# A change to a kernel

A Trainium2 kernel in raw Bass. Each change is traced through the code before it is run; then its result is given, and at the end why.

## The inputs

From the reference program:

~~~python
D_MODEL = 1024
BATCH = 1
SEQ = 256
DEPTH = 2
N_MIXERS = 2
N_SB_LAYERS = (DEPTH + 1) // 2
N_MLA_LAYERS = DEPTH // 2
Q_BLOCK = 128
EPS = 1e-6
SB_HEADS = 16
SB_HEAD_DIM = D_MODEL // SB_HEADS
MLA_HEADS = 16
MLA_Q_LORA = 256
MLA_KV_LORA = 128
MLA_NOPE_DIM = 64
MLA_ROPE_DIM = 32
MLA_V_DIM = 64
ROPE_THETA = 10000.0
D_FF = 2816
FFN_RESIDUAL_WEIGHT = 0.5
N_NORMS_PER_LAYER = 6
N_A_LAYERS = DEPTH // 2
N_B_LAYERS = DEPTH - N_A_LAYERS
M_HEADS = 4
M_DV = D_MODEL // M_HEADS
M_DK = M_DV // 2
M_CHUNK = 64
GATE_CAP = 15.0
M_QK_W = M_HEADS * M_DK
M_V_W = M_HEADS * M_DV
M_IN_COLS = 2 * M_QK_W + 2 * M_V_W + 2 * M_HEADS
M_SPLITS = [M_QK_W, 2 * M_QK_W, 2 * M_QK_W + M_V_W, 2 * M_QK_W + 2 * M_V_W, 2 * M_QK_W + 2 * M_V_W + M_HEADS]
A_HEAD_DIM = 64
A_Q_HEADS = D_MODEL // A_HEAD_DIM
A_KV_HEADS = 4
A_GROUP = A_Q_HEADS // A_KV_HEADS
WINDOW = 128
ROPE_DIM = A_HEAD_DIM // 4
ROPE_THETA_2 = 500000.0
D_FF_2 = 4 * D_MODEL
PLE_DIM = 256
LN_EPS = 1e-5
def setup_inputs(seed=0):
    out = dict(first_inputs(seed))
    for name, value in second_inputs(seed + 1).items():
        if name != "x":
            out[name + "_2"] = value
    return out
def setup_inputs(seed=0):
    import zlib
    import numpy as np
    out = dict(_drawn_inputs(seed))
    spreads = {}
    factors = {'a_b_igate_2': 64.0,
     'a_head_norm_g_2': 36.907,
     'kv_b_2': 8.0,
     'b_b_q_2': 50.167,
     'b_sinks_2': 8.0,
     'b_b_o_2': 4.262,
     'ple_b_gate_2': 8.0}
    for name, (base, spread) in spreads.items():
        noise = np.random.default_rng([zlib.crc32(name.encode()), seed]).standard_normal(out[name].shape)
        drawn = base * np.exp(spread * noise) if base else spread * noise
        out[name] = __import__('jax').numpy.asarray(drawn.astype(out[name].dtype))
    for name, factor in factors.items():
        out[name] = (out[name] * factor).astype(out[name].dtype)
    return out
~~~

## The kernel

This version passes the check below. Parts that the changes do not touch are left out, as marked.

~~~python
from contextlib import ExitStack
import numpy as np
import concourse.bass as bass
from concourse import mybir
F32 = mybir.dt.float32
F32R = mybir.dt.float32r
I32 = mybir.dt.int32
ALU = mybir.AluOpType
ACT = mybir.ActivationFunctionType
AX = mybir.AxisListType
P = 128
S = 256
T = S // P
D = 1024
KD = D // P
BANK = 512
RAW = 2
RING = 4
UNIT = 2048
GW = 256
# ... lines 21 to 23 left out
MG = FF2 // GW
EPS = 1e-6
LN_EPS = 1e-5
HEADS = 16
HD = 64
PAIRS = HEADS // 2
QB = 3 * P
NG = 12 * KD + 3
Q_LORA, KV_LORA, ROPE, NOPE = 256, 128, 32, 64
MLA_IN = Q_LORA + KV_LORA + ROPE
# ... lines 34 to 37 left out
M_DK = 128
# ... lines 39 to 47 left out
VECTORS_USED = {"ffn": 1, "sb": 1, "mla": 1, "mlstm": 3, "swa": 5, "mlp": 2, "ple": 1}
STAGES = ["ffn", "sb", "ffn", "ffn", "mla", "ffn", "mlstm", "mlp", "ple", "swa", "mlp", "ple"]
class Chain:
    def __init__(self, eng, sem):
        self.eng, self.sem, self.n = eng, sem, 0
    def link(self, ins):
        self.n += 1
        ins.then_inc(self.sem, 1)
        self.eng.wait_ge(self.sem, self.n)
    def count(self, ins):
        self.n += 1
        ins.then_inc(self.sem, 1)
def inverse_frequencies(theta, width):
    return (np.float32(theta) ** (-(np.arange(0, width, 2, dtype=np.float32) / np.float32(width)))).astype(np.float32)
def build(nc, a, out):
    ctx = ExitStack()
    with ctx:
        def sb(name, shape, dt=F32):
            return ctx.enter_context(nc.sbuf_tensor(name, shape, dt))
        def sem(name):
            return ctx.enter_context(nc.semaphore(name))
        x = sb("x_rows", [P, T, D])
        xn = sb("scratch_rows", [P, T, D])
        xT = sb("turned_halves", [P, 2, KD, S], F32R)
        xTh, xTl = xT[:, 0], xT[:, 1]
        raw = sb("weights_raw", [P, RAW, UNIT])
        whi = sb("weights_high", [P, RING, UNIT], F32R)
        wlo = sb("weights_low", [P, RING, UNIT], F32R)
# ... lines 76 to 78 left out
        vec = sb("row_vectors", [P, 3, D])
# ... lines 80 to 83 left out
        eps = sb("eps", [P, 3])
        stat = sb("stat", [P, 64])
        with nc.sbuf_tensor("work_front", [P, 9216], F32), nc.sbuf_tensor("softplus_halves", [P, 2, 4, QB], F32R) as halves, \
                nc.sbuf_tensor("exact_masks", [P, 4, P], F32R) as sb_masks:
# ... lines 88 to 107 left out
        acc = ctx.enter_context(nc.psum_tensor("acc", [P, T, D], F32))
        wk = ctx.enter_context(nc.psum_tensor("wk", [P, 4, BANK], F32))
        landed = [sem(f"unit_landed_{s}") for s in range(RAW + 1)]
        high_ready = sem("unit_high_ready")
        first_landed = sem("first_half_landed")
        first_high = sem("first_half_high")
        first_low = sem("first_half_low")
        unit_ready = sem("unit_ready")
        unit_done = sem("unit_done")
# ... lines 117 to 121 left out
        gains_kept = sem("gains_kept")
        vec_loaded = [sem(f"vec_loaded_{s}") for s in range(3)]
        ident_ready = sem("ident_ready")
        std_ready = sem("root_mean_square_ready")
# ... lines 126 to 131 stand in the diff
        half_sum = sem("first_half_mean")
        half_result = sem("result_first_half_ready")
        x_half = sem("x_first_half_ready")
# ... lines 135 to 138 left out
        turned_high = sem("turned_high_ready")
        turned_kept = sem("turned_kept")
# ... lines 141 to 143 left out
        hidden_made = sem("hidden_made")
# ... lines 145 to 147 left out
        dve_chain = sem("dve_chain")
# ... lines 149 to 153 left out
        pos_turned = sem("positions_turned")
# ... lines 155 to 209 left out
        def slot(tensor, u, k):
            return ring(tensor, u).rearrange("p (k n) -> p k n", k=k)
        NARROW = {}
        for name, U, _ in plan:
# ... lines 214 to 217 left out
        def part(tensor, u):
            if u not in NARROW:
                return ring(tensor, u)
            k, n = NARROW[u]
            return slot(tensor, u, k)[:, :, 0:n]
# ... lines 223 to 227 left out
        for name in STAGES:
            HALF_AT.append(HALF_AT[-1] + {"ffn": T, "mlp": T, "ple": 0}.get(name, 1))
            X_HALF_AT.append(X_HALF_AT[-1] + (0 if name == "ple" else T))
        def half_done(s, U, t):
            if t and STAGES[s - 1] not in ("ffn", "mlp"):
                return unit_done, U - 1
            return half_result, HALF_AT[s - 1] + t + 1
        def whole_done(s, U, t):
# ... lines 236 to 241 stand in the diff
            return U + (r if r < 2 else 2 * r - 2)
        def mlp_down_unit(U, r):
# ... lines 244 to 295 left out
        mla_s = {n: sem("mla_" + n) for n in ATT + ("in_ready", "q_rows", "v_first", "k_copied", "squares", "c_scaled", "c_read",
                                                    "c_rows", "cq_turned", "ckv_turned", "cq_high", "ckv_high", "cq_kept",
                                                    "ckv_kept")}
# ... lines 299 to 524 left out
        def _(pe):
            def wait_unit(u):
                pe.wait_ge(unit_ready, u + 1)
            def product(dst, left, right, first, last):
                (lh, ll), (rh, rl) = left, right
                nc.tensor.matmul(dst, lh, rh, start=first, stop=False)
                nc.tensor.matmul(dst, lh, rl, start=False, stop=False)
                return nc.tensor.matmul(dst, ll, rh, start=False, stop=last)
# ... lines 533 to 542 left out
            def turn(m, src, ready, t, scaled=False, first_half=None):
# ... lines 544 to 547 left out
                for k in range(KD):
                    if first_half is not None and k == KD // 2:
                        pe.wait_ge(*ready(t))
                    dst = wk[:, k // 2, t * S + (k % 2) * P:t * S + (k % 2 + 1) * P]
# ... lines 552 to 559 left out
            def wait_turned(b, t, of_rows):
                if fresh[t] is not None:
                    pe.wait_ge(of_rows, KD * fresh[t] + 4 * t + b + 1)
                if mix_fresh[0] is not None:
                    pe.wait_ge(mix_kept, KD // 2 * mix_fresh[0] + b + 1)
            def pair_rows(dst, b, t, weights, k0):
                r = slice(t * P, (t + 1) * P)
                wait_turned(b, t, turned_high)
                for k in (2 * b, 2 * b + 1):
                    wh, wl = weights(k - k0)
                    nc.tensor.matmul(dst, xTh[:, k, r], wh, start=k == 0, stop=False)
                    nc.tensor.matmul(dst, xTh[:, k, r], wl, start=False, stop=False)
                wait_turned(b, t, turned_kept)
                for k in (2 * b, 2 * b + 1):
                    mm = nc.tensor.matmul(dst, xTl[:, k, r], weights(k - k0)[0], start=False, stop=k == KD - 1)
                if b == KD // 2 - 1:
                    fresh[t] = mix_fresh[0] = None
                return mm
            def half_up(u, h, bank):
                wh, wl = slot(whi, u, 8), slot(wlo, u, 8)
# ... lines 580 to 588 left out
            def joined_half(u, h, bank):
                wh, wl = slot(whi, u, 8), slot(wlo, u, 8)
                c = slice(h * P, (h + 1) * P)
                both = wk[:, bank + h, :]
                for k in range(KD):
                    nc.tensor.matmul(both.rearrange("p (c s) -> p c s", c=2), wh[:, k, c], xT[:, :, k, :], start=k == 0, stop=False,
                                     skip_group_check=True)
                for k in range(KD):
                    mm = nc.tensor.matmul(both[:, 0:S], wl[:, k, c], xTh[:, k, :], start=False, stop=k == KD - 1,
                                          skip_group_check=True)
                return mm
            def group_joined(u, bank):
# ... lines 601 to 626 stand in the diff
                        mm = nc.tensor.transpose(dst[:, k * S + t * P:k * S + (t + 1) * P], rows(k, t), ident[:, :])
                mm.then_inc(hidden_turned, 1)
            def down_tile(u, b, t, first, last):
                wh, wl = slot(whi, u, 2), slot(wlo, u, 2)
                r = slice(t * P, (t + 1) * P)
                for k, c in ((0, 0), (1, 0), (0, 1), (1, 1)) if last else ((0, 0), (0, 1), (1, 0), (1, 1)):
                    n = slice(c * BANK, (c + 1) * BANK)
# ... lines 634 to 656 left out
            def row_tile(u, dst, k0, t, n):
                wh, wl = slot(whi, u, 4), slot(wlo, u, 4)
# ... lines 659 to 669 stand in the diff
                                if t == 0:
                                    wait_unit(u + h)
                                mm = row_tile(u + h, dst(t, c), 4 * h, t, n)
                                if t == T - 1:
                                    mm.then_inc(unit_done, 1)
                            if t == 0:
                                mm.then_inc(result, 1)
                    else:
                        for h in range(2):
                            wait_unit(u + h)
                            for t in range(T):
                                mm = row_tile(u + h, dst(t, c), 4 * h, t, n)
                            mm.then_inc(unit_done, 1)
            def out_product(U, name, o):
# ... lines 684 to 694 left out
                for t in range(T):
                    for c in range(2):
# ... lines 697 to 701 left out
                        elif c == 0:
                            mm.then_inc(half_result, 1)
                    if t == 0:
                        mm.then_inc(result, 1)
            def ffn(U, H, turn_second, between):
# ... lines 707 to 713 stand in the diff
                group_joined(U + 3, 2)
                down(0)
                for r in range(2, FG):
# ... lines 717 to 719 left out
                    pe.wait_ge(hidden_made, H + r)
                    if r < FG - 1:
                        group_joined(up, 2)
                        down(r - 1)
                    else:
# ... lines 725 to 731 stand in the diff
                for r in range(2):
                    turn_hidden(turned_hidden(2, r), lambda k, t: hid[:, t, r * GW + k * P:r * GW + (k + 1) * P])
                joined_half(U + 2, 1, 0).then_inc(unit_done, 1)
                for r in range(2, MG):
                    if r == 3:
                        pe.wait_ge(hidden_ready, H + 2)
                    if r > 3:
                        pe.wait_ge(hidden_made, H + r - 1)
# ... lines 740 to 746 left out
                pe.wait_ge(hidden_made, H + MG - 1)
# ... lines 748 to 753 left out
            def sb_stage(U, turn_second):
                row_product(U, lambda t, c: acc[:, t, c * BANK:(c + 1) * BANK], turn_second=turn_second)
                def group(n, half):
# ... lines 757 to 760 left out
                    wh, wl = slot(whi, U + 4 + n, 8), slot(wlo, U + 4 + n, 8)
# ... lines 762 to 767 left out
                def out_tile(u, c, k0, t):
                    wait_unit(u)
                    wh, wl = slot(whi, u, 4), slot(wlo, u, 4)
# ... lines 771 to 899 left out
            def mla_stage(U, turn_second):
                def turn_cq(t):
                    pe.wait_ge(mla_s["c_scaled"], t + 1)
                    if t:
                        pe.wait_ge(mla_s["cq_kept"], 2)
# ... lines 905 to 908 left out
                def turn_ckv(t):
# ... lines 910 to 912 left out
                    nc.tensor.transpose(wk[:, 1, t * P:(t + 1) * P], xn[:, t, 2 * P:3 * P], ident[:, :])
                    nc.tensor.transpose(wk[0:MLA_W, 1, S + t * P:S + (t + 1) * P], xn[:, t, 3 * P:3 * P + MLA_W],
                                        ident[:, :]).then_inc(mla_s["ckv_turned"], 1)
                def q_tile(u, t, dsts):
# ... lines 917 to 947 stand in the diff
                pe.wait_ge(mla_s["ckv_kept"], 4)
                u = U + 4
                wait_unit(u)
                wh, wl = whi[:, u % RING, :], wlo[:, u % RING, :]
# ... lines 952 to 959 left out
                def v_tile(t):
                    wh, wl = slot(whi, u, HEADS), slot(wlo, u, HEADS)
# ... lines 962 to 992 left out
            def mlstm_stage(U, turn_second, o):
# ... lines 994 to 996 left out
                wh, wl = slot(whi, u, 8), slot(wlo, u, 8)
# ... lines 998 to 1054 left out
                turn_half("mlstm", 0)
                pe.wait_ge(ml["v_kept"], 2)
                outputs(2)
# ... lines 1058 to 1064 stand in the diff
                    return row_tile(U + 4 + h, acc[:, t, BANK:D], 4 * h, t, BANK)
                wait_unit(U + 4)
                second_half(0, 0)
# ... lines 1068 to 1082 left out
                def scores(p):
# ... lines 1084 to 1091 left out
                    for s, q, kk in heads:
                        nc.tensor.matmul(s[:, P:QB], q[:, P:S], kk, start=True, stop=True,
                                         skip_group_check=True).then_inc(swa_s["scores_ready"], 1)
                def turn_late():
                    pe.wait_ge(swa_s["roped"], 2)
                    for b in range(2):
                        for e in range(2):
                            for t in range(T):
                                at = BANK + e * S + t * P
                                mm = nc.tensor.transpose(acc[:, b, at:at + P], swa_pairs[:, t, 4 + 2 * b + e, :], ident[:, :])
# ... lines 1102 to 1108 stand in the diff
                for t in range(T):
                    r = slice(t * P, (t + 1) * P)
                    if t:
                        pe.wait_ge(ple_s["biased"], T * n + 1)
                    for c in range(2):
                        for k in range(2):
                            q = slice(c * BANK, (c + 1) * BANK)
                            dst = acc[:, 0, q] if t else wk[:, c, :]
# ... lines 1117 to 1127 left out
            for s, (name, U, n) in enumerate(plan):
                scaled = name in ("ffn", "sb", "mla")
# ... lines 1130 to 1132 left out
                def turn_second(turn_rows=turn_rows, s=s):
                    if s == 0:
                        pe.wait_ge(pos_made, 1)
                        nc.tensor.transpose(acc[:, 1, BANK:BANK + 4], pos_rows[:, :], ident[0:4, 0:4]).then_inc(pos_turned, 1)
                    turn_rows(1)
# ... lines 1138 to 1165 left out
        def _(act):
# ... lines 1167 to 1174 left out
            def split_to(u):
                while next_unit[0] < min(u, TOTAL):
                    split(next_unit[0])
                    next_unit[0] += 1
# ... lines 1179 to 1184 left out
            def square_halves(t, src, waits, at, scale):
# ... lines 1186 to 1196 left out
                A(stat[:, at + 2:at + 3], stat[:, at:at + 1], ACT.Sqrt, scale=scale / D,
                  bias=stat[:, 40 + at:41 + at]).then_inc(std_ready, 1)
            def keep_turned(m, gain, t, pairs=range(KD // 2)):
                r = slice(t * P, (t + 1) * P)
                for b in pairs:
                    act.wait_ge(turned, KD * m + 4 * t + b + 1)
                    if gain is None:
                        A(xTh[:, 2 * b:2 * b + 2, r], wk[:, b, t * S:(t + 1) * S].rearrange("p (k s) -> p k s", k=2),
                          ACT.Copy).then_inc(turned_high, 1)
                    else:
                        for k in (2 * b, 2 * b + 1):
                            ins = A(xTh[:, k, r], wk[:, b, t * S + (k % 2) * P:t * S + (k % 2 + 1) * P], ACT.Copy,
                                    scale=gain[:, k:k + 1])
                        ins.then_inc(turned_high, 1)
            def keep_mixed(name, o, pairs):
                for b in pairs:
                    act.wait_ge(mix_turned, KD // 2 * o + b + 1)
                    A(xTh[:, 2 * b:2 * b + 2, :].rearrange("p k s -> p (k s)"), mix_bank(name, b),
                      ACT.Copy).then_inc(mix_high, 1)
            def enter_first(m, gain):
# ... lines 1217 to 1219 left out
                A(slot(whi, 0, 8)[:, 0:4, :], slot(raw, 0, 8)[:, 0:4, :], ACT.Copy).then_inc(first_high, 1)
# ... lines 1221 to 1223 left out
                A(slot(whi, 0, 8)[:, 4:8, :], slot(raw, 0, 8)[:, 4:8, :], ACT.Copy).then_inc(high_ready, 1)
# ... lines 1225 to 1231 left out
            def leave_rms(s, half, U, m, gain, scaled):
# ... lines 1233 to 1240 left out
                else:
                    keep_turned(m, gain, 0)
                result_square(1)
                if scaled:
                    keep_turned(m, gain, 0)
# ... lines 1246 to 1251 stand in the diff
                    act.wait_ge(var_ready, T * norms + t + 1)
                    A(stat[:, 2 + t:3 + t], stat[:, 11 + 2 * t:12 + 2 * t], ACT.Sqrt,
                      bias=eps[:, 2:3]).then_inc(dev_ready, 1)
                    if t == 0:
                        keep_turned(m, None, 0)
                        split_to(U + 3)
                keep_turned(m, None, 1)
            def leave_ple(n, U, m):
                act.preload_act_table_set("sigmoid_and_others")
                for t in range(T):
                    act.wait_ge(ple_s["biased"], T * n + t + 1)
                    A(xn[:, t, :], xn[:, t, :], ACT.Sigmoid).then_inc(ple_s["gate"], 1)
# ... lines 1264 to 1269 left out
            def hidden_step(h, back, bank, source, buffer, func, unit, splits, sums):
# ... lines 1271 to 1283 left out
                act.wait_ge(hidden_made, h + 1)
                A(hTh[:, buffer].rearrange("p k s -> p (k s)"), hid[:, buffer, :], ACT.Copy).then_inc(hidden_high, 1)
# ... lines 1286 to 1333 left out
                def weights(h):
                    act.wait_ge(sbs["logits_ready"], h + 1)
                    if h >= 4:
                        act.wait_ge(sbs["out_ready"], h - 3)
                    A(sb_a[:, h % 4, :], wk[:, h % 4, 0:QB], ACT.Exp).then_inc(sbs["weights_ready"], 1)
# ... lines 1339 to 1429 left out
            def mlstm_stage(U, o):
# ... lines 1431 to 1434 left out
                def deviation(p):
                    act.wait_ge(ml["var_ready"], p + 1)
                    A(ml_half[:, 4 * p:4 * p + 4], ml_var[:, 4 * p:4 * p + 4], ACT.Sqrt,
                      bias=eps[:, 2:3]).then_inc(ml["dev_ready"], 1)
# ... lines 1439 to 1472 left out
            act.dma_start(gain_rows[0:12 * KD, :], g.rearrange("l n (k p) -> (l n k) p", p=P)).then_inc(gains_loaded, 16)
            act.dma_start(gain_rows[12 * KD:12 * KD + 2, :],
                          a["mla_q_norm"].rearrange("l (k p) -> (l k) p", p=P)).then_inc(gains_loaded, 16)
            act.dma_start(gain_rows[12 * KD + 2:NG, :], a["mla_kv_norm"]).then_inc(gains_loaded, 16)
            act.preload_act_table_set("sqrt_and_others")
            act.wait_ge(eps_ready, 3)
            before = None
            for s, (name, U, n) in enumerate(plan + [(None, TOTAL, 0)]):
                scaled = name in ("ffn", "sb", "mla")
                gain = None
                if scaled:
                    col = {"ffn": (6 * (n // 2) + 4 * (n % 2)), "sb": 2, "mla": 8}[name] * KD
                    gain = gain_cols[:, col:col + KD]
                if before is None:
                    enter_first(m, gain)
                if before in ("ffn", "sb", "mla"):
                    if s == 1:
# ... lines 1490 to 1497 stand in the diff
                before = name
                m += 1
# ... lines 1500 to 1520 left out
        def _(dve):
            chain = Chain(dve, dve_chain)
            V = nc.vector
            next_unit = [0]
            def split(u):
                dve.wait_ge(high_ready, u + 1)
                V.tensor_tensor(part(wlo, u), part(raw, u), part(whi, u).bitcast(F32), ALU.subtract).then_inc(unit_ready, 1)
            def split_to(u):
                while next_unit[0] < min(u, TOTAL):
                    split(next_unit[0])
                    next_unit[0] += 1
            def keep_turned(m, gain, t, pairs=range(KD // 2)):
                r = slice(t * P, (t + 1) * P)
                for b in pairs:
                    dve.wait_ge(turned_high, KD * m + 4 * t + b + 1)
                    if gain is None:
                        V.tensor_tensor(xTl[:, 2 * b:2 * b + 2, r], wk[:, b, t * S:(t + 1) * S].rearrange("p (k s) -> p k s", k=2),
                                        xTh[:, 2 * b:2 * b + 2, r].bitcast(F32), ALU.subtract).then_inc(turned_kept, 1)
                    else:
                        for k in (2 * b, 2 * b + 1):
                            ins = V.scalar_tensor_tensor(xTl[:, k, r], wk[:, b, t * S + (k % 2) * P:t * S + (k % 2 + 1) * P],
                                                         gain[:, k:k + 1], xTh[:, k, r].bitcast(F32),
                                                         ALU.mult, ALU.subtract)
                        ins.then_inc(turned_kept, 1)
# ... lines 1545 to 1568 left out
            def enter_first(m, gain):
                def first_half(c, after, done):
                    k = slice(4 * c, 4 * c + 4)
                    dve.wait_ge(after, 1)
                    V.tensor_tensor(slot(wlo, 0, 8)[:, k, :], slot(raw, 0, 8)[:, k, :], slot(whi, 0, 8)[:, k, :].bitcast(F32),
                                    ALU.subtract).then_inc(done, 1)
# ... lines 1575 to 1589 left out
            def mean_first(at, scale):
                means[0] += 1
                dve.wait_ge(half_squared, means[0])
                V.tensor_scalar(stat[:, 40 + at:41 + at], stat[:, 34 + at:35 + at], scale / D, scale * EPS,
                                ALU.mult, ALU.add).then_inc(half_sum, 1)
            def leave_rms(s, U, nv, m, gain, scaled, ahead):
                dve.wait_ge(vec_loaded[nv % 3], 16 * (nv // 3 + 1))
                def weighted(t):
                    for c, done in enumerate((half_done, whole_done)):
                        n = column_half(c)
                        dve.wait_ge(*done(s, U, t))
                        if c == 0:
                            mean_first(t, 4.0 if STAGES[s - 1] == "ffn" else 1.0)
                        else:
                            dve.wait_ge(squared, stds[0] + 1)
                        chain.count(V.tensor_tensor(xn[:, t, n], acc[:, t, n], vec[:, nv % 3, n], ALU.mult))
                def add(t):
                    for c, ready in enumerate((x_half, x_ready)):
# ... lines 1608 to 1615 stand in the diff
                weighted(0)
# ... lines 1617 to 1635 stand in the diff
                dve.wait_ge(act_ready, h + 1)
                V.tensor_tensor(hid[:, buffer, :], hid[:, buffer, :], z, ALU.mult).then_inc(hidden_made, 1)
            def low_hidden(h, buffer):
                dve.wait_ge(hidden_high, h + 1)
                V.tensor_tensor(hTl[:, buffer].rearrange("p k s -> p (k s)"), hid[:, buffer, :],
                                hTh[:, buffer].rearrange("p k s -> p (k s)").bitcast(F32),
                                ALU.subtract).then_inc(hidden_ready, 1)
            def open_hidden(U, H, r):
                split(U + 3)
                dve.wait_ge(unit_done, U + 2)
# ... lines 1646 to 1652 stand in the diff
                        V.tensor_tensor(hid[:, t, :], hid[:, t, :], acc[:, t, 0:BANK], ALU.mult).then_inc(hidden_made, 1)
                if r == 1:
                    split(U + 4)
                for j in range(r):
                    dve.wait_ge(hidden_high, H + j + 1)
                    V.tensor_tensor(hTl[:, j].rearrange("p k s -> p (k s)"), turned_hidden(r, j),
                                    hTh[:, j].rearrange("p k s -> p (k s)").bitcast(F32),
                                    ALU.subtract).then_inc(hidden_ready, 1)
# ... lines 1661 to 1684 left out
            def mlp(U, H, n):
# ... lines 1686 to 1760 left out
            def attention(name, o, U, sm, scale, bias, sink, after_two):
# ... lines 1762 to 1791 left out
                def outputs(c):
# ... lines 1793 to 1799 left out
                    for t in range(T):
                        ins = V.tensor_tensor(xn[:, t, c * BANK:(c + 1) * BANK].rearrange("p (h w) -> p h w", w=HD),
# ... lines 1802 to 1804 left out
                for h in range(HEADS):
# ... lines 1806 to 1813 left out
                    if sink and h == 7:
                        dve.wait_ge(sm["fill_ready"], 5)
                        V.tensor_copy(swa_qT[:, 6:8, :], acc[:, 1, BANK:D].rearrange("p (e s) -> p e s", e=2)).then_inc(sm["fill_v"], 1)
# ... lines 1817 to 1823 left out
            def mla_stage(U, outs):
                k_rows = xn[:, :, 3 * P + NOPE:3 * P + MLA_W]
                def scale_cq(t):
                    dve.wait_ge(mla_s["squares"], 2 * t + 2)
# ... lines 1828 to 1838 stand in the diff
                def lows_cq(t):
                    r = slice(t * P, (t + 1) * P)
                    dve.wait_ge(mla_s["cq_high"], t + 1)
                    for k in range(2):
                        V.scalar_tensor_tensor(xTl[:, k, r], wk[:, 0, k * S + t * P:k * S + (t + 1) * P],
                                               gain_cols[:, 96 + k:97 + k], xTh[:, k, r].bitcast(F32),
                                               ALU.mult, ALU.subtract).then_inc(mla_s["cq_kept"], 1)
                def lows_ckv(t):
                    r = slice(t * P, (t + 1) * P)
                    dve.wait_ge(mla_s["ckv_high"], t + 1)
# ... lines 1849 to 1870 stand in the diff
                split_to(U + 5)
                dve.wait_ge(unit_done, U + 4)
                V.tensor_copy(work[:, 1536 + D:1536 + D + BANK], wk[:, 3, :]).then_inc(mla_s["fill_v"], 1)
                V.tensor_copy(work[:, 1536:1536 + D], acc[:, 1, :]).then_inc(mla_s["rows_kept_v"], 1)
# ... lines 1875 to 1887 left out
            def mlstm_stage(U, outs):
# ... lines 1889 to 1891 left out
                V.tensor_scalar(ML_PRE, wk[0:8, 0, 0:S], gate_bias[0:8, 0:1], None, ALU.add).then_inc(ml["biased"], 1)
# ... lines 1893 to 1898 left out
                V.scalar_tensor_tensor(ML_FORGET, ML_PRE, 0.0, ML_LOG, ALU.min, ALU.subtract).then_inc(ml["gates_ready"], 1)
# ... lines 1900 to 1943 left out
                    V.tensor_tensor(var, var, den, ALU.mult).then_inc(ml["var_ready"], 1)
# ... lines 1945 to 1978 left out
            def swa_stage(U, outs, nv):
                split_to(U + 4)
                dve.wait_ge(unit_done, U + 2)
                dve.wait_ge(vec_loaded[nv % 3], 16 * (nv // 3 + 1))
                for t in range(T):
                    ins = V.tensor_tensor(swa_kv[:, t, :], acc[:, t, BANK:D], vec[:, nv % 3, 0:BANK], ALU.add)
# ... lines 1985 to 1987 left out
                dve.wait_ge(vec_loaded[nv % 3], 16 * (nv // 3 + 1))
                def keep_rows(c):
                    dve.wait_ge(unit_done, U + 4 + 2 * c)
                    n = slice(c * BANK, (c + 1) * BANK)
                    for t in range(T):
                        ins = V.tensor_tensor(swa_q[:, t, 8 * c:8 * c + 8, :].rearrange("p (i e) w -> p e i w", e=2),
# ... lines 1994 to 1999 left out
                dve.wait_ge(dve_chain, chain.n)
# ... lines 2001 to 2004 left out
                keep_fills(swa_s, range(1, 3), 0, swa_qT, P, 2)
                dve.wait_ge(bias_ready, 3)
# ... lines 2007 to 2013 stand in the diff
                    dve.wait_ge(*(half_done, whole_done)[c](s, U, t))
                    n = column_half(c)
                    return V.scalar_tensor_tensor(x[:, t, n], x[:, t, n], ALPHA if bias is None else 1.0, acc[:, t, n],
                                                  ALU.mult, ALU.add)
                def half_stats(t, c):
                    return V.bn_stats(stat[:, 40 + 12 * t + 6 * c:46 + 12 * t + 6 * c], x[:, t, column_half(c)])
                def normalize(t):
# ... lines 2021 to 2029 stand in the diff
                    for c, ready in enumerate((x_half, x_ready)):
                        n = column_half(c)
                        V.scalar_tensor_tensor(row[:, n], row[:, n], y, vec[:, (nv + 1) % 3, n], ALU.mult, ALU.add).then_inc(ready, 1)
                for c in range(2):
# ... lines 2034 to 2047 stand in the diff
            def add_bias(bias):
                dve.wait_ge(vec_loaded[bias % 3], 16 * (bias // 3 + 1))
                for t in range(T):
                    chain.link(V.scalar_tensor_tensor(x[:, t, :], x[:, t, :], ALPHA, vec[:, bias % 3, :], ALU.mult, ALU.add))
            def leave_ple(s, U, n, nv, m):
                dve.wait_ge(vec_loaded[nv % 3], 16 * (nv // 3 + 1))
                for t in range(T):
# ... lines 2055 to 2058 left out
                    V.tensor_tensor(xn[:, t, :], acc[:, t, :], vec[:, nv % 3, :], ALU.add).then_inc(ple_s["biased"], 1)
# ... lines 2060 to 2069 left out
                def add(t):
                    V.tensor_tensor(x[:, t, :], x[:, t, :], xn[:, t, :], ALU.add).then_inc(x_ready, 1)
# ... lines 2072 to 2117 left out
            before = None
            for s, (name, U, n) in enumerate(plan + [(None, TOTAL, 0)]):
                scaled = name in ("ffn", "sb", "mla")
                gain = None
                if scaled:
                    col = {"ffn": (6 * (n // 2) + 4 * (n % 2)), "sb": 2, "mla": 8}[name] * KD
                    gain = gain_cols[:, col:col + KD]
                if before is None:
                    enter_first(m, gain)
# ... lines 2127 to 2133 stand in the diff
                nv += VECTORS_USED[before] if before else 0
                before = name
# ... lines 2136 to 2171 left out
~~~

## The check

Each version is built for the chip and then run in the instruction-level simulator with its race detector on. The run must end, and the outputs must be finite and agree with the reference within bounds. A version can fail by a data race, a semaphore race, a deadlock, NaN or inf, wrong values, a read of memory that it has not written, or a refusal by the build. The simulator fills memory that was never written with NaN and refuses most reads of bytes that still belong to an earlier tile.

## Change 1, to the kernel above

~~~diff
--- before.py
+++ after.py
@@ -126,6 +126,7 @@
         eps_ready = sem("eps_ready")
         var_ready = sem("variance_ready")
         dev_ready = sem("deviation_ready")
+        row_added = sem("row_added")
         scales_ready = sem("rms_scales_ready")
         squared = sem("result_squared")
         half_squared = sem("first_half_squared")
@@ -236,6 +237,8 @@
             return (unit_done, U) if t else (result, s)
         def column_half(c):
             return slice(c * BANK, (c + 1) * BANK)
+        def up_at(U):
+            return BANK if U else GW
         def ffn_units(U, r):
             return U + max(3 * r - 1, 0), U + max(3 * r, 1), U + 3 * r + 1
         def mlp_up_unit(U, r):
@@ -601,26 +604,57 @@
                 wait_unit(u)
                 joined_half(u, 0, bank)
                 joined_half(u, 1, bank).then_inc(unit_done, 1)
-            def group_rows(u, t, col):
-                wh, wl = slot(whi, u, 8), slot(wlo, u, 8)
-                for b in range(KD // 2):
-                    if u == 0 and t == 0 and b == 2:
+            def high_rows(dst, t, weights, pairs, k0):
+                r = slice(t * P, (t + 1) * P)
+                for b in pairs:
+                    wait_turned(b, t, turned_high)
+                    for k in (2 * b, 2 * b + 1):
+                        wh, wl = weights(k - k0)
+                        nc.tensor.matmul(dst, xTh[:, k, r], wh, start=k == 0, stop=False, skip_group_check=True)
+                        nc.tensor.matmul(dst, xTh[:, k, r], wl, start=False, stop=False, skip_group_check=True)
+            def low_rows(dst, t, weights, pairs, k0):
+                r = slice(t * P, (t + 1) * P)
+                for b in pairs:
+                    wait_turned(b, t, turned_kept)
+                    for k in (2 * b, 2 * b + 1):
+                        mm = nc.tensor.matmul(dst, xTl[:, k, r], weights(k - k0)[0], start=False, stop=k == KD - 1,
+                                              skip_group_check=True)
+                return mm
+            def group_piece(u, j, apart):
+                wh, wl = slot(whi, u + j, 8), slot(wlo, u + j, 8)
+                return (lambda t: acc[:, t, j * apart:j * apart + GW]), (lambda k: (wh[:, k, :], wl[:, k, :])), range(KD // 2), 0
+            def tile_piece(u, j, dst, n):
+                wh, wl = slot(whi, u + j, 4), slot(wlo, u + j, 4)
+                return dst, (lambda k: (wh[:, k, 0:n], wl[:, k, 0:n])), range(2 * j, 2 * j + 2), 4 * j
+            def open_rows(u, piece, turn_second, by_unit):
+                def high(j, t):
+                    dst, weights, pairs, k0 = piece(j)
+                    if t == 0 and u + j == 0:
+                        pe.wait_ge(first_low, 1)
+                        high_rows(dst(t), t, weights, range(2), k0)
                         wait_unit(0)
-                    mm = pair_rows(acc[:, t, col:col + GW], b, t, lambda k: (wh[:, k, :], wl[:, k, :]), 0)
+                        high_rows(dst(t), t, weights, range(2, KD // 2), k0)
+                        return
+                    if t == 0:
+                        wait_unit(u + j)
+                    high_rows(dst(t), t, weights, pairs, k0)
+                def low(j, t):
+                    dst, weights, pairs, k0 = piece(j)
+                    return low_rows(dst(t), t, weights, pairs, k0)
+                high(0, 0)
+                if by_unit:
+                    low(0, 0)
+                    high(1, 0)
+                else:
+                    high(1, 0)
+                    low(0, 0)
+                turn_second()
+                mm = low(1, 0)
+                for j in range(2):
+                    high(j, 1)
+                    low(j, 1).then_inc(unit_done, 1)
+                fresh[0] = fresh[1] = None
                 return mm
-            def open_rows(u, part, turn_second):
-                for t in range(T):
-                    if t:
-                        turn_second()
-                    for j in range(2):
-                        if t == 0:
-                            if u + j:
-                                wait_unit(u + j)
-                            else:
-                                pe.wait_ge(first_low, 1)
-                        mm = part(j, t)
-                        if t:
-                            mm.then_inc(unit_done, 1)
             def turn_hidden(dst, rows):
                 for k in range(2):
                     for t in range(T):
@@ -659,11 +693,11 @@
                 for b in (k0 // 2, k0 // 2 + 1):
                     mm = pair_rows(dst, b, t, lambda k: (wh[:, k, 0:n], wl[:, k, 0:n]), k0)
                 return mm
-            def row_product(U, dst, halves=2, n=BANK, last=False, turn_second=None):
+            def row_product(U, dst, halves=2, n=BANK, last=False, turn_second=None, by_unit=False):
                 for c in range(halves):
                     u = U + 2 * c
                     if c == 0 and turn_second is not None:
-                        open_rows(u, lambda j, t: row_tile(u + j, dst(t, 0), 4 * j, t, n), turn_second)
+                        open_rows(u, lambda j: tile_piece(u, j, lambda t: dst(t, 0), n), turn_second, by_unit)
                     elif last and c == halves - 1:
                         for t in range(T):
                             for h in range(2):
@@ -707,7 +741,7 @@
                 def down(r):
                     pe.wait_ge(hidden_ready, H + r + 1)
                     group_down(ffn_units(U, r + 1)[2], r % 2, r == 0)
-                open_rows(U, lambda j, t: group_rows(U + j, t, j * GW), turn_second)
+                open_rows(U, lambda j: group_piece(U, j, up_at(U)), turn_second, U == 0)
                 group_joined(U + 2, 0)
                 pe.wait_ge(hidden_made, H + 1)
                 turn_hidden(turned_hidden(1, 0), lambda k, t: hid[:, 0, t * GW + k * P:t * GW + (k + 1) * P])
@@ -725,7 +759,7 @@
                         group_up(up, 2)
                 last_down(U + 3 * FG - 2, H + FG - 1, 2, FG - 2, between)
             def mlp(U, H, turn_second, n):
-                open_rows(U, lambda j, t: group_rows(U + j, t, j * GW), turn_second)
+                open_rows(U, lambda j: group_piece(U, j, GW), turn_second, True)
                 wait_unit(U + 2)
                 joined_half(U + 2, 0, 0)
                 pe.wait_ge(hidden_made, H + 2)
@@ -917,31 +951,45 @@
                     wait_unit(u)
                     wh, wl = slot(whi, u, 2), slot(wlo, u, 2)
                     r = slice(t * P, (t + 1) * P)
+                    pe.wait_ge(mla_s["cq_high"], t + 1)
+                    pe.wait_ge(mla_s["c_read"], t + 1)
                     for k in range(2):
                         for c, dst in enumerate(dsts):
                             n = slice(c * BANK, (c + 1) * BANK)
-                            mm = product(dst, (xTh[:, k, r], xTl[:, k, r]), (wh[:, k, n], wl[:, k, n]), k == 0, k == 1)
+                            nc.tensor.matmul(dst, xTh[:, k, r], wh[:, k, n], start=k == 0, stop=False)
+                            nc.tensor.matmul(dst, xTh[:, k, r], wl[:, k, n], start=False, stop=False)
+                    pe.wait_ge(mla_s["cq_kept"], 2 * t + 2)
+                    for k in range(2):
+                        for c, dst in enumerate(dsts):
+                            mm = nc.tensor.matmul(dst, xTl[:, k, r], wh[:, k, c * BANK:(c + 1) * BANK], start=False, stop=k == 1)
                     return mm
                 def q_first(t):
                     return q_tile(U + 2, t, [acc[:, t, c * BANK:(c + 1) * BANK] for c in range(2)])
                 def q_rest(t):
                     return q_tile(U + 3, t, [wk[:, 2 + t, :]])
-                for h in range(2):
-                    wait_unit(U + h)
-                    mm = row_tile(U + h, acc[:, 0, 0:MLA_IN], 4 * h, 0, MLA_IN)
-                mm.then_inc(mla_s["in_ready"], 1)
+                pieces = [tile_piece(U, j, lambda t: acc[:, t, 0:MLA_IN], MLA_IN) for j in range(2)]
+                def high(j, t):
+                    dst, weights, pairs, k0 = pieces[j]
+                    high_rows(dst(t), t, weights, pairs, k0)
+                def low(j, t):
+                    dst, weights, pairs, k0 = pieces[j]
+                    return low_rows(dst(t), t, weights, pairs, k0)
+                for j in range(2):
+                    wait_unit(U + j)
+                    high(j, 0)
+                low(0, 0)
                 turn_second()
-                row_tile(U, acc[:, 1, 0:MLA_IN], 0, 1, MLA_IN).then_inc(unit_done, 1)
+                low(1, 0).then_inc(mla_s["in_ready"], 1)
+                high(0, 1)
+                high(1, 1)
+                low(0, 1).then_inc(unit_done, 1)
                 turn_cq(0)
-                row_tile(U + 1, acc[:, 1, 0:MLA_IN], 4, 1, MLA_IN).then_inc(unit_done, 1)
-                pe.wait_ge(mla_s["cq_kept"], 2)
-                pe.wait_ge(mla_s["c_read"], 1)
+                low(1, 1).then_inc(unit_done, 1)
+                fresh[0] = fresh[1] = None
                 q_first(0)
                 turn_ckv(0)
                 turn_cq(1)
                 q_rest(0).then_inc(mla_s["q_rows"], 1)
-                pe.wait_ge(mla_s["cq_kept"], 4)
-                pe.wait_ge(mla_s["c_read"], 2)
                 q_first(1).then_inc(unit_done, 1)
                 turn_ckv(1)
                 q_rest(1).then_inc(unit_done, 1)
@@ -1058,7 +1106,7 @@
                 outputs(3)
             def swa_stage(U, turn_second):
                 pe.wait_ge(ple_s["times"], 1)
-                row_product(U, lambda t, c: acc[:, t, BANK:D], halves=1, turn_second=turn_second)
+                row_product(U, lambda t, c: acc[:, t, BANK:D], halves=1, turn_second=turn_second, by_unit=True)
                 row_product(U + 2, lambda t, c: acc[:, t, 0:BANK], halves=1)
                 pe.wait_ge(swa_s["rows_kept_v"], 1)
                 def second_half(h, t):
@@ -1102,7 +1150,7 @@
                         mm.then_inc(swa_s["fill_ready"], 1)
                 attention("swa", swa_s, scores, between, turn_late)
             def ple_stage(U, n, turn_second):
-                row_product(U, lambda t, c: acc[:, t, c * BANK:(c + 1) * BANK], last=True, turn_second=turn_second)
+                row_product(U, lambda t, c: acc[:, t, c * BANK:(c + 1) * BANK], last=True, turn_second=turn_second, by_unit=True)
                 u = U + 4
                 wait_unit(u)
                 wh, wl = slot(whi, u, 2), slot(wlo, u, 2)
@@ -1246,6 +1294,20 @@
                     row_square(1)
                 split_to(U + 3)
                 keep_turned(m, gain, 1)
+            def leave_recurrent(norms, U, m):
+                act.preload_act_table_set("sqrt_and_others")
+                split_to(U + 2)
+                act.wait_ge(var_ready, T * norms + 1)
+                A(stat[:, 2:3], stat[:, 11:12], ACT.Sqrt, bias=eps[:, 2:3]).then_inc(dev_ready, 1)
+                keep_turned(m, None, 0)
+                act.wait_ge(row_added, 1)
+                chain.link(A(xn[:, 1, :], x[:, 1, :], ACT.Copy, accum_out=stat[:, 52:53]))
+                A(stat[:, 12:13], stat[:, 52:53], ACT.Copy, scale=-1.0 / D).then_inc(var_ready, 1)
+                act.wait_ge(var_ready, T * norms + 2)
+                chain.link(A(xn[:, 1, :], x[:, 1, :], ACT.Square, bias=stat[:, 12:13], accum_out=stat[:, 53:54]))
+                A(stat[:, 3:4], stat[:, 53:54], ACT.Sqrt, scale=1.0 / D, bias=eps[:, 2:3]).then_inc(dev_ready, 1)
+                split_to(U + 3)
+                keep_turned(m, None, 1)
             def leave_norm(norms, U, m):
                 act.preload_act_table_set("sqrt_and_others")
                 for t in range(T):
@@ -1490,8 +1552,11 @@
                         act.wait_ge(angles_ready, 1)
                         A(trig[:, :], angle[:, :], ACT.Sin).then_inc(trig_ready, 1)
                     leave_rms(s, before == "ffn", U, m, gain, scaled)
+                if before == "mlstm":
+                    leave_recurrent(norms, U, m)
+                elif before in ("mlp", "swa"):
+                    leave_norm(norms, U, m)
                 if before in ("mlstm", "mlp", "swa"):
-                    leave_norm(norms, U, m)
                     norms += 1
                 if before == "ple":
                     leave_ple(plan[s - 1][2], U, m)
@@ -1608,8 +1673,6 @@
                         n = column_half(c)
                         V.scalar_tensor_tensor(x[:, t, n], xn[:, t, n], stat[:, 8 + t:9 + t], x[:, t, n],
                                                ALU.mult, ALU.add).then_inc(ready, 1)
-                    if scaled:
-                        mean_first(4 + t, 1.0)
                 def inverse(t):
                     wait_std()
                     chain.link(V.reciprocal(stat[:, 8 + t:9 + t], stat[:, 2 + t:3 + t]))
@@ -1617,19 +1680,22 @@
                 inverse(0)
                 add(0)
                 if scaled:
+                    mean_first(4, 1.0)
                     scale_rows(0)
                 else:
                     keep_turned(m, gain, 0)
                 weighted(1)
                 inverse(1)
+                add(1)
                 if scaled:
                     keep_turned(m, gain, 0, range(2))
-                add(1)
-                if scaled:
+                    mean_first(5, 1.0)
                     keep_turned(m, gain, 0, range(2, KD // 2))
                     scale_rows(1)
+                if ahead == 2:
+                    split_to(U + 3)
                 keep_turned(m, gain, 1)
-                split_to(U + ahead)
+                split_to(U + 3)
             def add_halves(dst, bank):
                 return V.tensor_reduce(dst.rearrange("p (h s) -> p h s", h=2), joined(bank), AX.X, ALU.add)
             def keep_hidden(h, buffer, z):
@@ -1646,7 +1712,7 @@
                 if r == 1:
                     dve.wait_ge(act_ready, H + 1)
                     e = hid[:, 0, :].rearrange("p (t n) -> p t n", t=T)
-                    V.tensor_tensor(e, e, acc[:, :, GW:2 * GW], ALU.mult).then_inc(hidden_made, 1)
+                    V.tensor_tensor(e, e, acc[:, :, up_at(U):up_at(U) + GW], ALU.mult).then_inc(hidden_made, 1)
                 else:
                     for t in range(T):
                         dve.wait_ge(act_ready, H + t + 1)
@@ -1828,11 +1894,12 @@
                     chain.link(V.reciprocal(stat[:, 28 + 2 * t:30 + 2 * t], stat[:, 20 + 2 * t:22 + 2 * t]))
                     V.tensor_scalar(xn[:, t, 0:Q_LORA], acc[:, t, 0:Q_LORA], stat[:, 28 + 2 * t:29 + 2 * t],
                                     None, ALU.mult).then_inc(mla_s["c_scaled"], 1)
-                def scale_ckv(t):
+                def read_ckv(t):
                     chain.count(V.memset(xn[:, t, 3 * P:3 * P + NOPE], 0.0))
                     chain.count(V.tensor_copy(k_rows[:, t], acc[:, t, 3 * P:MLA_IN]))
                     V.tensor_scalar(xn[:, t, Q_LORA:3 * P], acc[:, t, Q_LORA:3 * P], stat[:, 29 + 2 * t:30 + 2 * t],
                                     None, ALU.mult).then_inc(mla_s["c_read"], 1)
+                def rotate_ckv(t):
                     dve.wait_ge(dve_chain, chain.n)
                     dve.wait_ge(trig_ready, 1)
                     rope(V, chain, k_rows.unsqueeze(2), sin1, cos1, ROPE // 2, 5632, [t]).then_inc(mla_s["c_rows"], 1)
@@ -1849,22 +1916,16 @@
                     V.scalar_tensor_tensor(xTl[:, 2, r], wk[:, 1, r], gain_cols[:, 98:99], xTh[:, 2, r].bitcast(F32),
                                            ALU.mult, ALU.subtract).then_inc(mla_s["ckv_kept"], 1)
                     V.tensor_copy(mla_kT[NOPE:MLA_W, 0, r], wk[NOPE:MLA_W, 1, S + t * P:S + (t + 1) * P]).then_inc(mla_s["ckv_kept"], 1)
-                def first_q_low(c):
-                    n = slice(c * UNIT // 2, (c + 1) * UNIT // 2)
-                    dve.wait_ge(high_ready, U + 3)
-                    return V.tensor_tensor(part(wlo, U + 2)[:, n], part(raw, U + 2)[:, n], part(whi, U + 2)[:, n].bitcast(F32),
-                                           ALU.subtract)
-                first_q_low(0)
                 scale_cq(0)
-                first_q_low(1).then_inc(unit_ready, 1)
-                next_unit[0] += 1
+                read_ckv(0)
                 lows_cq(0)
-                scale_ckv(0)
+                rotate_ckv(0)
                 split_to(U + 4)
                 scale_cq(1)
-                scale_ckv(1)
+                read_ckv(1)
                 lows_ckv(0)
                 lows_cq(1)
+                rotate_ckv(1)
                 dve.wait_ge(mla_s["q_rows"], 1)
                 V.tensor_copy(work[:, 0:D], acc[:, 0, :]).then_inc(mla_s["rows_kept_v"], 1)
                 lows_ckv(1)
@@ -2007,7 +2068,7 @@
                 dve.wait_ge(sinks_loaded, 16)
                 chain.link(V.tensor_scalar(minus_sinks[:, :], sinks[:, :], -1.0, None, ALU.mult))
                 attention("swa", outs, U, swa_s, HD ** -0.5, window, True, lambda: keep_rows(1))
-            def leave_norm(s, U, norms, nv, bias, m):
+            def leave_norm(s, U, norms, nv, bias, m, moments):
                 for n in (nv, nv + 1):
                     dve.wait_ge(vec_loaded[n % 3], 16 * (n // 3 + 1))
                 def add(t, c):
@@ -2021,9 +2082,13 @@
                     row = x[:, t, :]
                     halves = stat[:, 40 + 12 * t:52 + 12 * t]
                     mean_var = stat[:, 10 + 2 * t:12 + 2 * t]
-                    V.bn_aggr(mean_var, halves).then_inc(var_ready, 1)
-                    dve.wait_ge(var_ready, T * norms + t + 1)
-                    chain.link(V.scalar_tensor_tensor(row, row, mean_var[:, 0:1], vec[:, nv % 3, :], ALU.subtract, ALU.mult))
+                    if t and moments:
+                        dve.wait_ge(dev_ready, T * norms + t + 1)
+                    else:
+                        V.bn_aggr(mean_var, halves).then_inc(var_ready, 1)
+                        dve.wait_ge(var_ready, T * norms + t + 1)
+                    chain.link(V.scalar_tensor_tensor(row, row, mean_var[:, 0:1], vec[:, nv % 3, :],
+                                                      ALU.add if t and moments else ALU.subtract, ALU.mult))
                     dve.wait_ge(dev_ready, T * norms + t + 1)
                     y = stat[:, 8 + t:9 + t]
                     chain.link(V.reciprocal(y, stat[:, 2 + t:3 + t]))
@@ -2034,14 +2099,18 @@
                     chain.link(add(0, c))
                     chain.link(half_stats(0, c))
                 normalize(0)
-                for c in range(2):
-                    chain.count(add(1, c))
+                chain.count(add(1, 0))
+                if moments:
+                    add(1, 1).then_inc(row_added, 1)
+                else:
+                    chain.count(add(1, 1))
                 keep_turned(m, None, 0)
                 split_to(U + 2)
                 dve.wait_ge(dve_chain, chain.n)
-                for c in range(2):
-                    chain.count(half_stats(1, c))
-                dve.wait_ge(dve_chain, chain.n)
+                if not moments:
+                    for c in range(2):
+                        chain.count(half_stats(1, c))
+                    dve.wait_ge(dve_chain, chain.n)
                 normalize(1)
                 keep_turned(m, None, 1)
                 split_to(U + 3)
@@ -2127,7 +2196,8 @@
                 if before in ("ffn", "sb", "mla"):
                     leave_rms(s, U, nv, m, gain, scaled, 2 if name == "mla" else 3)
                 if before in ("mlstm", "mlp", "swa"):
-                    leave_norm(s, U, norms, nv + VECTORS_USED[before] - 2, nv + 2 if before == "swa" else None, m)
+                    leave_norm(s, U, norms, nv + VECTORS_USED[before] - 2, nv + 2 if before == "swa" else None, m,
+                               before == "mlstm")
                     norms += 1
                 if before == "ple":
                     leave_ple(s, U, plan[s - 1][2], nv, m)
~~~

### Trace

1. Hunks in order.
- New semaphore `row_added`.
- `up_at(U)`: the second piece of an FFN's first group goes to column 512 of `acc` if U is nonzero, else 256.
- `group_rows` and the old `open_rows` become `high_rows`, `low_rows`, `group_piece`, `tile_piece` and a new `open_rows`. High products run before low ones, and `turn_second()` comes before `low(1, 0)`.
- `row_product`, `ffn`, `mlp`, `swa_stage` and `ple_stage` pass `by_unit`.
- PE `mla_stage`: new waits in `q_tile`, and the first product is reordered.
- ACT `leave_recurrent` handles the exit of mlstm.
- DVE `leave_rms`: `mean_first` moves, and there is an earlier `split_to(U + 3)` for mla.
- `open_hidden` reads at `up_at(U)`.
- DVE `mla_stage`: `scale_ckv` is split into read and rotate, and `first_q_low` is gone.
- DVE `leave_norm` gains `moments`.

2. Do interleaved groups clear each other's has_written bits? The Trainium skill's PSUM page says that a `first_mm` matmul clears a whole 2 KiB bank over its quadrants. At U == 0 and in `mlp` the pieces are columns 0:256 and 256:512 of one bank, and `by_unit` is True. The order is `high(0, 0)`, `low(0, 0)`, `high(1, 0)`, so piece 0 is summed before piece 1 starts. With U nonzero, `high(1, 0)` precedes `low(0, 0)`, but the columns are 512:768, another bank. For t = 1 each piece closes before the next opens. `tile_piece` has one destination for j = 0 and 1: start falls only at k = 0 in `high(0, ...)`, stop at k = 7 in `low(1, ...)`. Sums are intact.

3. Does `acc[:, t, 512:768]` still hold a result being read? Every FFN with U nonzero follows ffn, sb or mla. `weighted(t)` and the squares read `acc[:, t]` before `inverse(t)` and `add(t)`. The turn of row t follows those, and `high_rows` waits `turned_high`. The position transpose into `acc[:, 1, BANK:BANK + 4]` occurs only at s == 0, where `up_at` gives 256. The multiply reads `acc[:, :, up_at(U):up_at(U) + GW]` with an SBUF partner, so it has one PSUM input, and U agrees on both engines. `down(0)` waits `hidden_ready`, which follows that read.

4. Can `turn_second()` write a wk bank that DVE still reads? The turn of t = 1 writes `wk[:, k // 2, S:2S]`, while `keep_turned(m, gain, 0)` reads columns 0:S of the same bank. With `group_piece`, `low(0, 0)` waits `turned_kept` for b = 0..3, so all reads are done. With `tile_piece` it waits only b = 0, 1, so banks 2 and 3 need another order. In sb and mla, DVE issues `keep_turned(m, gain, 0, range(2, KD // 2))` before `scale_rows(1)`, which makes the rows turned. In ple after mlp, `leave_norm` runs `keep_turned(m, None, 0)` before `normalize(1)`, and in mlstm after ffn, `leave_rms` runs `keep_turned(m, gain, 0)` before `add(1)`. ACT's reads are covered by `turned_high` in `high(1, 0)`. For swa the deciding lines are the rest of `leave_ple` and the opening of `turn`, which are left out; this stays unresolved.

5. `wait_turned` uses `fresh`. It is no longer cleared per pair but at the end of `open_rows` and in mla after `low(1, 1)`. Repeated waits have the same values (for b = 3, t = 1: 8m + 8), so they cost nothing. Later `row_tile` calls see None only after every kept value was waited for. `unit_done` still rises once per unit, in unit order.

6. U == 0: `first_low` covers k 0..3, `wait_unit(0)` the rest, and `high(1, 0)` waits unit 1. `low(0, 0)` follows both waits. No new cycle appears.

7. The mla entrance on PE: `low(0, 0)`, turn, `low(1, 0)` raising `in_ready`, then t = 1 in another bank of `acc`. `turn_cq(0)` writes wk bank 0 after `low(0, 1)` waited b = 0, 1 of t = 1, so its readers are done. The new xT k = 0, 1 values for t = 0 replace ones last read by `high(0, 0)` and `low(0, 0)`, earlier on PE and ordered through the transpose.
- `q_first(0)` needs `cq_high` 1, `c_read` 1 and `cq_kept` 2. DVE does `scale_cq(0)`, `read_ckv(0)`, `lows_cq(0)` in that order, and none needs `q_first`.
- For t = 1: `scale_cq(1)`, `read_ckv(1)`, `lows_ckv(0)`, `lows_cq(1)`, `rotate_ckv(1)`. PE needs `c_scaled` 2 for `turn_cq(1)`, then `cq_kept` 4 and `c_read` 2 for `q_first(1)`, and only then `turn_ckv(1)`. The late rotation blocks nobody earlier.
- `rotate_ckv` waits `dve_chain` at `chain.n`, which includes the memset and the copy. `c_read` rises on the last DVE read of `acc[:, t]`.

8. Unit U+2 of mla: does anyone split it? DVE `split_to(U + 3)` now does, before `keep_turned(m, gain, 1)`. ACT runs `split_to(U + 3)` before its own `keep_turned(m, gain, 1)`, so `high_ready` U+3 arrives without the turned rows. The later `split_to(U + 4)` takes unit U+3 only; the removed `next_unit[0] += 1` is balanced.

9. `mean_first` order: indexes 0, 4, 1, 5 remain, matching the order of half squares. `mean_first(5)` waits ACT's row square of row 1, which needs `add(1)`, already issued. ACT's `keep_turned(m, gain, 0)` precedes that square and depends on the row 0 turn only.

10. `leave_recurrent` against `leave_norm` with norms = 0. DVE raises `var_ready` to 1 with `bn_aggr`; ACT waits 1, so its own increment is always the second. DVE skips its increment for t = 1, so the total stays T per norm and the next norm starts at 3. `row_added` rises once, since mlstm stands once in `STAGES`.
- ACT reads all of `x[:, 1, :]` after `row_added`, raised by the second half's add; the first half's add is earlier on DVE's FIFO.
- `add(1, 1)` left the chain, yet DVE's in-place write of row 1 waits `dev_ready` 2, which follows ACT's Square and so `row_added`.
- The ACT chain name is set up in omitted lines, if at all.

11. Numbers: column 52 is the sum and column 12 is minus the mean. Column 53 is the sum of squares of x plus that bias, and column 3 is Sqrt(sum / D + eps). `mean_var` for t = 1 is columns 12:14 and DVE uses `ALU.add`, so the sign agrees. Columns 52:64 belong to row 1's bn statistics, not taken here. `xn[:, 1, :]` is scratch: the mixed rows were turned before the end of the output product whose result `row_added` follows.

12. Deadlock at mlstm's exit: ACT splits U+1, makes deviation 0, keeps row 0, then waits `row_added`. DVE adds row 1 before `keep_turned(m, None, 0)`, splits to U+2, then waits `dev_ready` 2. ACT's `split_to(U + 3)` needs a raw slot freed by an earlier DVE split. It closes.

13. Nothing printed produces a failure. The riskiest new access is the row 1 turn into wk banks 2 and 3 before `low(1, 0)`; DVE's `keep_turned` before `scale_rows(1)`, `normalize(1)` or, in mlstm, `add(1)` orders it in sb, mla, ple and mlstm, and swa remains a residual doubt. The forecast is a pass.

Verdict before the run: it passes the check (chance of passing: 74 in 100).

### Result

The version passed the check.

## Why change 1 passed

A near version failed with a data race:

~~~text
PsumBankConflict: PSUM bank conflict (core 0): PE WRITE(acc) and the earlier DVE READ(acc) both use PSUM bank 3, partitions 0-31, and nothing orders them: the earlier instruction is DVE instruction #26 and engine PE is only synchronized with DVE instructions through #25.
Prior Instruction I-12507 : DVE TensorCopy wait:S[positions_turned]>=1 out=[dt.float32@positions_set:[[4, 128], [1, 4]]] in=[dt.float32@acc_set+1536:[[2048, 128], [1, 4]]]  update:S[gains_kept]++1
[cut]
~~~

From that version to this one:

~~~diff
--- before.py
+++ after.py
@@ -238,4 +238,6 @@
         def column_half(c):
             return slice(c * BANK, (c + 1) * BANK)
+        def up_at(U):
+            return BANK if U else GW
         def ffn_units(U, r):
             return U + max(3 * r - 1, 0), U + max(3 * r, 1), U + 3 * r + 1
@@ -740,5 +742,5 @@
                     pe.wait_ge(hidden_ready, H + r + 1)
                     group_down(ffn_units(U, r + 1)[2], r % 2, r == 0)
-                open_rows(U, lambda j: group_piece(U, j, BANK), turn_second, U == 0)
+                open_rows(U, lambda j: group_piece(U, j, up_at(U)), turn_second, U == 0)
                 group_joined(U + 2, 0)
                 pe.wait_ge(hidden_made, H + 1)
@@ -1711,5 +1713,5 @@
                     dve.wait_ge(act_ready, H + 1)
                     e = hid[:, 0, :].rearrange("p (t n) -> p t n", t=T)
-                    V.tensor_tensor(e, e, acc[:, :, BANK:BANK + GW], ALU.mult).then_inc(hidden_made, 1)
+                    V.tensor_tensor(e, e, acc[:, :, up_at(U):up_at(U) + GW], ALU.mult).then_inc(hidden_made, 1)
                 else:
                     for t in range(T):
~~~

The easiest place to break was the first FFN, where U is 0. There `turn_second` transposes the positions into `acc[:, 1, BANK:BANK + 4]`. That is element 1024 + 512 = 1536, byte 6144 of the partition, so bank 3. DVE copies those four columns out.

The near version placed the second piece at `BANK` for every U, so for t = 1 PE wrote `acc[:, 1, 512:768]`, also bank 3. The message names a DVE TensorCopy from `acc_set+1536` that raises `gains_kept`, as instruction #26, with PE synchronized only through #25. The PE instruction is not named; likely it is a matmul of `high(1, 1)`.

`return BANK if U else GW` keeps the piece in columns 256:512 when U is 0. Row 1 then starts at element 1280, in bank 2, and `open_hidden` reads the same columns. Sharing a bank with piece 0 is safe because `U == 0` passes `by_unit`, so `low(0, 0)` ends piece 0 before `high(1, 0)` starts; for t = 1 each piece also closes before the next.

The deciding rule comes from the message: a PE write and an earlier DVE read of one bank and the same partitions need an order. The Trainium skill's PSUM page agrees, guarding by bank and quadrant.

The trace in hindsight. Step 3 decided it: the position transpose occurs "only at s == 0, where `up_at` gives 256". It did not name the DVE copy that reads those columns, and step 13 ranked the wk turn as riskier, while the near run failed on acc bank 3.

Step 5 is false in "no longer cleared per pair": `pair_rows` cleared `fresh[t]` only at `b == KD // 2 - 1`, the last of four pairs, and still does.

Step 4's doubt over swa, step 10's over the ACT chain and step 11's claim on `xn[:, 1, :]` rested on left-out lines; step 12's freed raw slots did too. The pass settles these for the simulator only; the chip is not run.

To carry over. When a matmul's destination moves to another PSUM bank, list every side use of that bank in each stage, including one-off transposes and the copies that read them, and find what orders each use by another engine before the new write.
